# A change to a kernel

A Trainium2 kernel in raw Bass. Each change is traced through the code before it is run; then its result is given, and at the end why.

## The inputs

From the reference program:

~~~python
D_MODEL = 1024
BATCH = 1
SEQ = 256
DEPTH = 2
N_BRANCH = 4
HEAD_DIM = 64
BRANCH_WIDTH = D_MODEL // N_BRANCH
N_HEADS = BRANCH_WIDTH // HEAD_DIM
NORM_EPS = 1e-6
RW_DECAY_LORA = 64
RW_AAA_LORA = 64
RW_GATE_LORA = 128
RW_DECAY_SCALE = 0.606531
RW_LN_EPS = 64e-5
SB_BLOCK = 128
RET_CHUNK = 128
RET_GN_EPS = 1e-5
ROPE_BASE = 10000.0
CONV_WIDTH = 31
CONV_LN_EPS = 1e-5
D_FF = 2816
N_EXPERTS = 8
TOP_K = 2
D_FF_EXPERT = 1408
MOE_BLOCK = 256
RW_IN = 3 * BRANCH_WIDTH + RW_DECAY_LORA + RW_AAA_LORA + RW_GATE_LORA
SB_IN = 3 * BRANCH_WIDTH
RET_IN = 4 * BRANCH_WIDTH
CONV_IN = 2 * BRANCH_WIDTH
N_IN = RW_IN + SB_IN + RET_IN + CONV_IN
MIX_SPLITS = [RW_IN, RW_IN + SB_IN, RW_IN + SB_IN + RET_IN]
RW_SPLITS = [BRANCH_WIDTH, 2 * BRANCH_WIDTH, 3 * BRANCH_WIDTH,
             3 * BRANCH_WIDTH + RW_DECAY_LORA, 3 * BRANCH_WIDTH + RW_DECAY_LORA + RW_AAA_LORA]
DEPTH_2 = 1
N_HEADS_2 = 8
N_KV_GROUPS = 2
GROUP_SIZE = N_HEADS_2 // N_KV_GROUPS
CMP_STRIDE = 16
def setup_inputs(seed=0):
    out = dict(first_inputs(seed))
    for name, value in second_inputs(seed + 1).items():
        if name != "x":
            out[name + "_2"] = value
    return out
def setup_inputs(seed=0):
    import zlib
    import numpy as np
    out = dict(_drawn_inputs(seed))
    spreads = {}
    factors = {'rw_w2': 3.013,
     'rw_k_k': 15.136,
     'rw_ln_b': 8.0,
     'sb_q_norm': 3.072,
     'sb_k_norm': 2.737,
     'conv_b': 7.087,
     'conv_ln_b': 8.0,
     'q_norm_gain_2': 8.0,
     'k_norm_gain_2': 8.0,
     'cmp_b1_2': 8.0,
     'lru_ba_2': 64.0,
     'lru_bx_2': 45.236,
     'rel_bias_2': 5.845}
    for name, (base, spread) in spreads.items():
        noise = np.random.default_rng([zlib.crc32(name.encode()), seed]).standard_normal(out[name].shape)
        drawn = base * np.exp(spread * noise) if base else spread * noise
        out[name] = __import__('jax').numpy.asarray(drawn.astype(out[name].dtype))
    for name, factor in factors.items():
        out[name] = (out[name] * factor).astype(out[name].dtype)
    return out
~~~

## The kernel

This version passes the check below. Parts that the changes do not touch are left out, as marked.

~~~python
import concourse.bass as bass
import numpy as np
from concourse import mybir
F32 = mybir.dt.float32
U32 = mybir.dt.uint32
I32 = mybir.dt.int32
F32R = mybir.dt.float32r
ALU = mybir.AluOpType
ACT = mybir.ActivationFunctionType
AX = mybir.AxisListType
P = 128
T = 256
# ... lines 13 to 16 left out
RING = 11
HIS = 3
HD = 64
CH = 32
NCH = T // CH
# ... lines 22 to 25 left out
TAPS = 31
# ... lines 27 to 45 left out
PCOL = {}
# ... lines 47 to 55 left out
QCOL = {}
# ... lines 57 to 71 left out
EPS_COL = {"norm": 0, "sbq": 1, "rwln": 2, "gn": 3, "one": 4}
# ... lines 73 to 101 left out
    before = (same & (i[:, None] < i[None, :])).astype(np.float32)
    upto = (same & (i[:, None] <= i[None, :])).astype(np.float32)
# ... lines 104 to 106 left out
    put("eps", np.tile(np.array([NORM_EPS, NORM_EPS * HD, RW_LN_EPS, GN_EPS, 1.0, 0, 0, 0], np.float32), (P, 1)))
# ... lines 108 to 119 left out
    def done(self, engine, name=None, by=1):
        self.count[engine] += by
        if name:
            assert (self.section, name) not in self.steps, name
            self.steps[self.section, name] = (engine, self.count[engine])
        return self.sem[engine], by
    def after(self, name, section=None):
        engine, n = self.known[section or self.section, name] if self.known is not None else ("pe", 1)
        return self.sem[engine], n
def program(nc, dram, known):
    plan = Plan(nc, known)
    after, done = plan.after, plan.done
    blk_in = [nc.alloc_semaphore(f"block_in_slot{s}") for s in range(RING)]
    blk_used = nc.alloc_semaphore("blocks_used")
    sb = lambda name, *dims: nc.alloc_sbuf_tensor(name, [P, int(np.prod(dims))], F32)[:, :]
# ... lines 135 to 149 left out
    banks = {n: nc.alloc_psum_tensor(f"bank_{n}", [P, 512], F32)[:, :] for n in ("P0", "P1", "Z0", "Z1", "O", "C", "Y", "X")}
# ... lines 151 to 153 left out
    C = lambda name, i=0, n=None: col(cst, CCOL, name, i, n)
    eps = lambda name: C("eps", EPS_COL[name], 1)
# ... lines 156 to 204 left out
    cut.at = at
# ... lines 206 to 208 left out
    cut.at[0] = start + a * n
# ... lines 210 to 213 left out
    pe.matmul(out, hi, x_hi, start=start, stop=False, skip_group_check=True)
    pe.matmul(out, hi, x_lo, start=False, stop=False, skip_group_check=True)
    return pe.matmul(out, lo, x_hi, start=False, stop=stop, skip_group_check=True)
def load_blocks(env, sp, first, last):
    for n in range(first, last):
        if n >= RING:
            sp.wait_ge(env["blk_used"], n - RING + 1)
        sp.dma_start(env["ring"][:, n % RING, :], env["dram"]["stream"][n]).then_inc(env["blk_in"][n % RING], 16)
class Blocks:
# ... lines 223 to 225 left out
    def next(self):
        slot, r = (self.first + self.n) % RING, (self.first + self.n) // RING
        self.pe.wait_ge(self.env["blk_in"][slot], (r + 1) * 16)
        self.n += 1
        return self.env["ring"][:, slot, :]
    def col(self):
        return self.next().rearrange("p (k n) -> p k n", k=KD)
    def split(self, k=KD):
        slot, part = (self.first + self.n) % RING, self.splits % len(self.slots)
# ... lines 235 to 237 left out
        return (self.slots[part].rearrange("p (k n) -> p k n", k=k),
                self.env["ring_lo"][:, slot, :].rearrange("p (k n) -> p k n", k=k))
# ... lines 240 to 246 left out
class HiParts:
# ... lines 248 to 250 left out
        self.done = env["sem"]("blocks_hi_parts_written", section)
    def upto(self, count):
        env, a = self.env, self.a
        for i in range(self.n, min(count, len(self.blocks))):
            n = self.first + self.blocks[i]
            slot = n % RING
            a.wait_ge(env["blk_in"][slot], (n // RING + 1) * 16)
            if i >= len(self.slots):
                a.wait_ge(env["blk_used"], self.first + self.blocks[i - len(self.slots)] + 1)
            elif self.first:
                a.wait_ge(env["blk_used"], self.first)
            a.activation(self.slots[i % len(self.slots)], env["ring"][:, slot, :], ACT.Copy)\
             .then_inc(self.done, 1)
            self.n = i + 1
class LoParts:
# ... lines 266 to 269 left out
        self.done = env["sem"]("blocks_lo_parts_written", section)
    def upto(self, count):
        env, v = self.env, self.v
        for i in range(self.n, min(count, len(self.blocks))):
            slot = (self.first + self.blocks[i]) % RING
            v.wait_ge(self.hi_done, i + 1)
# ... lines 276 to 282 stand in the diff
    after, done, ident, C = env["after"], env["done"], env["ident"], env["C"]
    cut = carver(env)
    cut.at[0] = SPARE_AT
# ... lines 286 to 308 left out
def mix_section(env, layer):
    nc, dram, x, banks, h_hi, h_lo = (env[n] for n in ("nc", "dram", "x", "banks", "h_hi", "h_lo"))
    after, done, C, eps, ident, col, plan = (env[n] for n in ("after", "done", "C", "eps", "ident", "col", "plan"))
    first = MIX1_AT if layer else 0
    P0, P1, Z0, Z1, BO, BC, BY, BX = (banks[n] for n in ("P0", "P1", "Z0", "Z1", "O", "C", "Y", "X"))
    pair = lambda b: b.rearrange("p (j t) -> p j t", j=2)
    quad = lambda b: b.rearrange("p (j t) -> p j t", j=4)
    cut = carver(env)
    prm = env["params"][:, layer]
    R = lambda name, i=0, n=1: col(prm, PCOL, name, i, n)
# ... lines 319 to 321 left out
    KR = cut(2, NCH, 2, P)
    BK = cut(2, 2, NCH, P)
# ... lines 324 to 327 left out
    MT = cut(2, 4, P)
# ... lines 329 to 331 left out
    yT = MT[:, 0].rearrange("p a n -> p (a n)").rearrange("p (j t) -> p j t", j=2)
    cut.at[0] = region_at
# ... lines 334 to 337 left out
    cut.at[0] = max(cut.at[0], region_end)
# ... lines 339 to 343 left out
    rg, acc, scr = (cut(2, T) for _ in range(3))
# ... lines 345 to 348 left out
    assert cut.at[0] <= SPARE_AT, cut.at[0]
    cut.at[0] = SPARE_AT
    sbqn, sbkn = cut(2, T), cut(2, T)
# ... lines 352 to 358 stand in the diff
    mview = merged.rearrange("p k t -> p (k t)")
    rq, rkk, rqr, rkr = (mview[:, i * 512:(i + 1) * 512].rearrange("p (j t) -> p j t", j=2) for i in range(4))
    sqx = merged
# ... lines 362 to 368 left out
    def gpsimd(g):
# ... lines 370 to 372 left out
        if layer == 0:
            g.memset(KR, 0.0).then_inc(*done("pool"))
        g.memset(BK, 0.0).then_inc(*done("pool"))
        g.memset(u[:, :, 0:PAD], 0.0).then_inc(*done("pool", "zeroed"))
    def tensor(pe):
# ... lines 378 to 389 left out
        def project_values():
            for b in range(4):
                hi, lo = blocks.split(2)
                for i in range(2):
                    k = 2 * b + i
                    for a in range(TT2):
                        s = slice(a * P, (a + 1) * P)
                        mm = three_passes(pe, (P0, P1)[a], h_hi[:, k, s], h_lo[:, k, s], hi[:, i, :], lo[:, i, :],
# ... lines 398 to 403 left out
        for k in range(KD):
# ... lines 405 to 408 left out
            mm = pe.matmul(BX[:, 0:T], C("ones"), sqx[:, k, :], start=(k == 0), stop=(k == KD - 1))
        mm.then_inc(*done("pe", "ssx"))
        bank_of = [P0, P1]
        readers = {}
        def take(bank, reader):
            if bank.tensor.name in readers:
                pe.wait_ge(*after(readers[bank.tensor.name]))
            readers[bank.tensor.name] = reader
# ... lines 417 to 443 left out
        pe.matmul(BX, C("headones"), flat(scr), start=True, stop=True).then_inc(*done("pe", "kk_ss"))
# ... lines 445 to 456 left out
        pe.matmul(BC, C("headones"), flat(scr), start=True, stop=True).then_inc(*done("pe", "rkr_sum"))
# ... lines 458 to 463 left out
        take(BX, "sbq_rms")
        pe.wait_ge(*after("sbq_sq"))
        pe.matmul(BX, C("headones"), flat(sbo), start=True, stop=True).then_inc(*done("pe", "sbq_ss"))
        in_proj("conv_a")
        take(BX, "sbk_rms")
        pe.wait_ge(*after("sbk_sq"))
        pe.matmul(BX, C("headones"), flat(sbo), start=True, stop=True).then_inc(*done("pe", "sbk_ss"))
        in_proj("conv_b")
# ... lines 472 to 486 left out
        def apply(branch, y, ready):
            pe.wait_ge(*after(ready))
            w = [blocks.next(), blocks.next()]
            for q in range(4):
                bank = bank_of[turn[0] % 2]
                turn[0] += 1
                take(bank, f"applied_{branch}_{q}")
                for j in range(2):
                    d = 2 * q + j
                    for c in range(2):
                        mm = pe.matmul(bank[:, j * T:(j + 1) * T], w[c][:, d * P:(d + 1) * P], y[:, c, :],
                                       start=(c == 0), stop=(c == 1))
                        if c == 0:
                            blocks.release(mm)
                mm.then_inc(*done("pe", f"p_{branch}_{q}"))
            blocks.unreleased += 2
        def gram(c):
            z = Z0 if c % 2 == 0 else Z1
# ... lines 505 to 517 stand in the diff
            take(o, f"BK_{c}")
            for w in range(2):
                for j in range(2):
                    mm = pe.transpose(quad(o)[:, 2 * w + j, :], BK[:, w, j, c, :], ident)
# ... lines 522 to 526 left out
        def mt_of(g, k):
            return [G[:, 4 * g + i, 0, :] for i in range(4)] if k == 0 else [MT[:, k % 2, i, :] for i in range(4)]
        def squares(g, k):
# ... lines 530 to 535 left out
            for i in range(4):
                mm = pe.matmul(quad(BC)[:, i, :], mt[i], m[i], start=True, stop=True)
            mm.then_inc(*done("pe", f"p_M_{g}_{k}"))
            if k < 4:
                take(BX, f"MT_{g}_{k}")
                for i in range(4):
                    mm = pe.matmul(quad(BX)[:, i, :], m[i], mt[i], start=True, stop=True)
                mm.then_inc(*done("pe", f"p_MT_{g}_{k}"))
        def inverse(g, k):
# ... lines 545 to 547 left out
            for i in range(4):
                mm = pe.matmul(quad(BY)[:, i, :], M[:, k % 2, i, :], TI[:, 4 * g + i, :], start=True, stop=True)
# ... lines 550 to 585 left out
        take(Z1, "ret_std")
        pe.wait_ge(*after("ret_sq"))
        pe.matmul(Z1, C("headones"), flat(scr), start=True, stop=True).then_inc(*done("pe", "ret_ss"))
# ... lines 589 to 609 stand in the diff
            take(z, f"sb_sp_{hh}")
            pe.matmul(z[:, 0:T], sbk[b:b + HD, j, 0:P], sbq[b:b + HD, j, :], start=True, stop=False,
                      skip_group_check=True)
# ... lines 613 to 623 left out
        def scan_rhs(c):
            take(BC, f"rhs_{c}")
            if c:
                pe.wait_ge(*after(f"S_{c}"))
                for j in range(2):
                    pe.matmul(BC[:, 0:HD], KR[:, j, c, 0, :], S[:, c % 2, j, :], start=(j == 0), stop=False)
# ... lines 630 to 634 left out
        def scan_state(c):
            pe.wait_ge(*after(f"sa_{c}"))
            if c < NCH - 1:
                take(BC, f"S_{c + 1}")
                for j in range(2):
                    o = BC[:, (2 + j) * HD:(3 + j) * HD]
                    pe.matmul(o, BK[:, 0, j, c, :], sa, start=True, stop=False)
                    mm = pe.matmul(o, BK[:, 1, j, c, :], Vst[:, c, :], start=False, stop=True)
                mm.then_inc(*done("pe", f"p_S_{c + 1}"))
            y = BY[:, c * HD:(c + 1) * HD]
            if c:
                for j in range(2):
                    pe.matmul(y, KR[:, j, c, 1, :], S[:, c % 2, j, :], start=(j == 0), stop=False)
# ... lines 648 to 666 left out
        stream = gate_stream()
        def gate_products(count):
            for _ in range(count):
                next(stream)
# ... lines 671 to 675 left out
        for c in range(NCH):
            hh = c // 2
            scan_rhs(c)
# ... lines 679 to 692 stand in the diff
            take(bank, f"yT_{a}")
            pe.wait_ge(*after("yn"))
            for i in range(4):
                mm = pe.transpose(bank[0:HD, i * P:(i + 1) * P], yst[:, 4 * a + i, :], ident)
            mm.then_inc(*done("pe", f"p_yT_{a}"))
        gate_products(16)
        apply("rw", gg, "rw_out")
# ... lines 700 to 718 left out
        for q in range(4):
            pe.wait_ge(*after(f"sqx2_{q}"))
            for j in range(2):
                mm = pe.matmul(Z0[:, 0:T], C("ones"), sqx2[:, 2 * q + j, :], start=(q + j == 0), stop=(q + j == 4))
# ... lines 723 to 725 left out
    def scalar(a):
        def link(ins, name=None):
            ins.then_inc(*done("act", name))
            a.wait_ge(plan.sem["act"], plan.count["act"])
        def act(out, in_, func, name=None, **kw):
            link(a.activation(out, in_, func, **kw), name)
        hi = HiParts(env, a, first, MIX_SPLIT)
        if layer == 0:
            a.wait_ge(env["sem"]("early_constants_in", "load"), 16)
        act(small[:, 16:17], C("ones", 0, 1), ACT.Sqrt)
        for q in range(4):
            a.wait_ge(*(after(f"x_{q}", "dense") if layer else after(f"x_{2 * q + 1}", "load")))
            act(sqx[:, 2 * q:2 * q + 2, :], x[:, 2 * q:2 * q + 2, :], ACT.Square, f"sqx_{q}")
        hi.upto(2)
        a.wait_ge(*after("ssx"))
        act(az[:, 0:T], BX[:, 0:T], ACT.Sqrt, "x_rms", scale=1.0 / D, bias=eps("norm"))
# ... lines 742 to 747 left out
        for q in range(4):
            hi.upto(2 * q + 4)
            a.wait_ge(*after(f"p_rw_raw{q}"))
            act(praw[:, 2 * q:2 * q + 2, 1:T + 1], pair((P0, P1)[q % 2]), ACT.Copy, f"rw_raw{q}")
        hi.upto(10)
        a.wait_ge(*after("kkr"))
        act(scr, kk, ACT.Square, "kk_sq")
        hi.upto(12)
        a.wait_ge(*after("p_sbq_raw"))
        act(sbq, pair(P0), ACT.Copy, "sbq_raw")
        act(sbo, sbq, ACT.Square, "sbq_sq")
        act(pm[0:64, 4, :], pm[0:64, 4, :], ACT.Tanh, "lora_w_in")
        act(pm[:, 5, :], pm[:, 5, :], ACT.Tanh, "lora_g_th", scale=0.5)
        hi.upto(14)
        a.wait_ge(*after("p_sbk_raw"))
        act(sbk, pair(P1), ACT.Copy, "sbk_raw")
        a.wait_ge(*after("w0h"))
        a.wait_ge(*after("lora_w"))
        for j in range(2):
            act(sig[:, j, :], Z0[:, j * T:(j + 1) * T], ACT.Tanh, "thw" if j else None, scale=0.5, bias=w0h[:, j:j + 1])
        a.wait_ge(*after("lora_a"))
        for j in range(2):
            act(av[:, j, :], Z1[:, j * T:(j + 1) * T], ACT.Tanh, "tha" if j else None, scale=0.5,
                bias=w0h[:, 2 + j:3 + j])
        a.wait_ge(*after("kk_ss"))
        act(kn, pair(BX), ACT.Sqrt, "kk_norm")
        hi.upto(15)
        a.wait_ge(*after("cum"))
        act(eP, cumL, ACT.Exp, scale=-RW_SCALE)
        act(eN, cumL, ACT.Exp, scale=RW_SCALE)
        act(eM, prev, ACT.Exp, "decays", scale=-RW_SCALE)
        hi.upto(17)
        for i in range(2):
            a.wait_ge(*after(f"p_values_{i}"))
            act(values[:, :, i, :], pair((P0, P1)[i]), ACT.Copy, f"values_{i}")
        a.wait_ge(*after("lora_g"))
        act(gg, pair(BO), ACT.Copy, "g")
        for i, (name, out, b) in enumerate((("rq_raw", rq, P0), ("rk_raw", rkk, P1), ("rg", rg, P0))):
# ... lines 786 to 788 left out
        act(acc, rg, ACT.Tanh, "rg_th", scale=0.5)
        a.wait_ge(*after("sbq_ss"))
        act(sbqn, pair(BX), ACT.Sqrt, "sbq_rms", bias=eps("sbq"))
        act(sbo, sbk, ACT.Square, "sbk_sq")
        hi.upto(26)
        a.wait_ge(*after("p_conv_a"))
        act(u[:, :, PAD:PAD + T], pair(P1), ACT.Copy, "conv_a")
        a.wait_ge(*after("sbk_ss"))
        act(sbkn, pair(BX), ACT.Sqrt, "sbk_rms", scale=1.0 / HD, bias=eps("norm"))
        hi.upto(28)
        a.wait_ge(*after("p_conv_b"))
# ... lines 800 to 806 stand in the diff
            act(gates[:, slot, d:d + 2, :], pair((P1, P0)[gturn(q) % 2]), ACT.Tanh, f"gate_{q}", scale=0.5)
        gturn = lambda q: q if q < 8 else q + 8
        for c in range(NCH):
            hi.upto(28 + c)
            a.wait_ge(*after(f"p_BK_{c}"))
            act(BK[:, :, :, c, :], quad((BO, BC)[c % 2]).rearrange("p (w j) n -> p w j n", w=2), ACT.Copy, f"BK_{c}")
# ... lines 813 to 815 left out
        def m_copy(g, k):
            a.wait_ge(*after(f"p_M_{g}_{k}"))
            act(M[:, k % 2], quad(BC), ACT.Copy, f"M_{g}_{k}")
# ... lines 819 to 835 left out
        act(scr, rkk, ACT.Square, "ret_sq")
        m_copy(1, 2)
        hi.upto(43)
        a.wait_ge(*after("ret_ss"))
        act(rq, pair(Z1), ACT.Sqrt, "ret_std", scale=1.0 / HD, bias=eps("gn"))
# ... lines 841 to 871 stand in the diff
        a.wait_ge(*after("y_var"))
        act(small[:, 8:16], small[:, 0:8], ACT.Sqrt, "y_std", scale=1.0 / HD, bias=eps("rwln"))
        hi.upto(58)
# ... lines 875 to 881 left out
        act(small[:, 16:17], C("ones", 0, 1), ACT.Sqrt)
        for q in range(4):
            hi.upto(62 + 2 * q)
            a.wait_ge(*after(f"x_{q}"))
            act(sqx2[:, 2 * q:2 * q + 2, :], x[:, 2 * q:2 * q + 2, :], ACT.Square, f"sqx2_{q}")
# ... lines 887 to 890 left out
        act(az[:, 0:T], Z0[:, 0:T], ACT.Sqrt, "x2_rms", scale=1.0 / D, bias=eps("norm"))
        h_part("h2_hi", "h2")
    def vector(v):
        def link(ins, name=None):
            ins.then_inc(*done("dve", name))
            v.wait_ge(plan.sem["dve"], plan.count["dve"])
        tt = lambda out, a0, a1, op, name=None: link(v.tensor_tensor(out, a0, a1, op), name)
        ts = lambda out, a0, s1, s2, op0, op1=None, name=None: link(
            v.tensor_scalar(out, a0, s1, s2, op0) if op1 is None else v.tensor_scalar(out, a0, s1, s2, op0, op1), name)
        stt = lambda out, a0, s, a1, op0, op1, name=None: link(
            v.scalar_tensor_tensor(out=out, in0=a0, scalar=s, in1=a1, op0=op0, op1=op1), name)
        MUL, ADD, SUB, MAX = ALU.mult, ALU.add, ALU.subtract, ALU.max
        lo = LoParts(env, v, first, MIX_SPLIT)
        def h_part(name, hi_name, q):
            v.wait_ge(*after(f"{hi_name}_{q}"))
            k = slice(2 * q, 2 * q + 2)
            tt(h_lo[:, k, :], merged[:, k, :], h_hi[:, k, :].bitcast(F32), SUB, f"{name}_{q}")
        def normed(gain, name):
            link(v.reciprocal(az[:, 0:T], az[:, 0:T]))
            for k in range(KD):
                stt(merged[:, k, :], x[:, k, :], R(gain, k), az[:, 0:T], MUL, MUL, f"{name}_{k // 2}" if k % 2 else None)
# ... lines 912 to 918 left out
        ts(w0h, R("w0", 0, 4), 0.5, None, MUL, name="w0h")
        v.wait_ge(*after("praw_zeroed"))
        for q in range(4):
            lo.upto(2 * q + 4)
            v.wait_ge(*after(f"rw_raw{q}"))
            tt(scr, praw[:, 2 * q:2 * q + 2, 0:T], praw[:, 2 * q:2 * q + 2, 1:T + 1], SUB)
            for j in range(2):
                out = vv[:, j, :] if q == 2 else pm[:, 2 * q + j - (2 if q == 3 else 0), :]
                stt(out, scr[:, j, :], R("mu", 2 * q + j), praw[:, 2 * q + j, 1:T + 1], MUL, ADD,
# ... lines 928 to 959 left out
        for hh in range(4):
            lo.upto(18 + hh)
            j, b, c0 = hh // 2, (hh % 2) * HD, hh * CH
            tt(KR[b:b + HD, j, :, 0, c0:c0 + CH], chunks(kk, j, b), chunks(eM, j, b), MUL)
            tt(KR[b:b + HD, j, :, 1, c0:c0 + CH], chunks(pm, j, b), chunks(eP, j, b), MUL)
            tt(BK[b:b + HD, 0, j, :, c0:c0 + CH], chunks(kk, j, b), chunks(av, j, b), MUL)
            tt(BK[b:b + HD, 1, j, :, c0:c0 + CH], chunks(kp, j, b), chunks(eN, j, b), MUL,
# ... lines 967 to 978 left out
        ts(acc, acc, 0.5, 0.5, MUL, ADD)
        tt(rg, rg, acc, MUL, "rg_silu")
        def sb_norm(name, i):
            rms, raw = (sbqn, sbq) if name == "sbq" else (sbkn, sbk)
            if i == 0:
                v.wait_ge(*after(f"{name}_rms"))
            if i < 2:
                link(v.reciprocal(rms[:, i, :], rms[:, i, :]))
            else:
                stt(raw, raw, R("sb_q" if name == "sbq" else "sb_k"), rms, MUL, MUL, f"{name}_n")
        lo.upto(26)
        cos, sin = (C(n).unsqueeze(1).broadcast_to([P, 2, T]) for n in ("cos", "sin"))
        for raw, out, bank, swap, name in ((rq, rqr, BO, "swap_q", "rot_q"), (rkk, rkr, BC, "swap_k", "rot_k")):
            tt(out, raw, cos, MUL)
            v.wait_ge(*after(swap))
            tt(scr, pair(bank), sin, MUL, name)
            tt(out, out, scr, ADD, name + "_in")
        lo.upto(28)
        v.wait_ge(*after("conv_b"))
        stt(u[:, :, PAD:PAD + T], acc, 1.0, u[:, :, PAD:PAD + T], ADD, MUL)
        def taps(first, last):
            for k in range(first, last):
                for j in range(2):
                    w = R("dw", j * TAPS + k)
                    if k == 0:
                        ts(acc[:, j, :], u[:, j, 0:T], w, None, MUL)
                    else:
                        stt(acc[:, j, :], u[:, j, k:k + T], w, acc[:, j, :], MUL, ADD)
        for c in range(NCH):
            lo.upto(28 + c)
            v.wait_ge(*after(f"p_gram_{c}"))
            tt(G[:, c], quad((Z0, Z1)[c % 2]), C("grams").rearrange("p (a n) -> p a n", a=4), MUL, f"gram_{c}")
            if c % 4 == 3:
                g = c // 4
                v.wait_ge(*after(f"p_A_{g}"))
# ... lines 1014 to 1020 stand in the diff
        def mt_copy(g, k):
            v.wait_ge(*after(f"p_MT_{g}_{k}"))
            link(v.tensor_copy(MT[:, k % 2], quad(BX)), f"MT_{g}_{k}")
        def inverse_add(g, k):
            v.wait_ge(*after(f"p_TI_{g}_{k}"))
            t = TI[:, 4 * g:4 * g + 4, :]
            tt(t, t, quad(BY), ADD, f"TI_{g}_{k}")
# ... lines 1028 to 1035 left out
        def apply(branch, slot, banks2, pairs=range(4)):
            for q in pairs:
                v.wait_ge(*after(f"p_{branch}_{q}"))
                bank = pair(banks2[q % 2])
                last = branch == "rw"
                gt = gates[:, slot, 2 * q:2 * q + 2, :]
                out = merged[:, 2 * q:2 * q + 2, :]
                if branch == "ret":
                    stt(out, gt, 1.0, bank, ADD, MUL, f"applied_{branch}_{q}")
                else:
                    stt(scr, gt, 1.0, bank, ADD, MUL, f"applied_{branch}_{q}")
                    tt(out, out, scr, ADD, f"merged_{q}" if last else None)
                    if last and q:
                        h_part("m_lo", "m_hi", q - 1)
            if last:
                h_part("m_lo", "m_hi", 3)
# ... lines 1052 to 1057 left out
        for k in range(1, 5):
            inverse_add(0, k)
            lo.upto(37 + k)
            if k < 3:
                mt_copy(0, k + 1)
# ... lines 1063 to 1071 stand in the diff
        stt(rkk, pair(Z0), -1.0 / HD, rq, MUL, ADD, "ret_xc")
        inverse_add(1, 1)
        mt_copy(1, 2)
# ... lines 1075 to 1077 left out
        link(v.reciprocal(rq, rq))
        for j in range(2):
            stt(rkk[:, j, :], rkk[:, j, :], R("ret_gn", j), rq[:, j, :], MUL, MUL)
        tt(rg, rg, rkk, MUL, "ret_out")
        inverse_add(1, 2)
# ... lines 1083 to 1106 stand in the diff
            ts(rhsn, BC[:, 0:HD], -1.0, None, MUL, name=f"rhs_{c}")
            if c and c < NCH - 1:
                for j in range(2):
                    ts(Se[:, j, :], S[:, c % 2, j, :], dec[:, j, c:c + 1], None, MUL)
# ... lines 1111 to 1117 stand in the diff
                v.wait_ge(*after(f"sb_ln_{hh}"))
# ... lines 1119 to 1125 stand in the diff
                    o = BC[:, (2 + j) * HD:(3 + j) * HD]
                    d = dec[:, j, c:c + 1]
                    if c == 0:
# ... lines 1129 to 1134 stand in the diff
        link(v.tensor_reduce(small[:, 0:8], yst, AX.X, ADD))
        ts(small[:, 0:8], small[:, 0:8], 1.0 / HD, None, MUL)
        tt(yst, yst, small[:, 0:8].unsqueeze(2).broadcast_to([P, NCH, HD]), SUB)
        tt(ysq, yst, yst, MUL)
        link(v.tensor_reduce(small[:, 0:8], ysq, AX.X, ADD), "y_var")
        lo.upto(58)
# ... lines 1141 to 1147 stand in the diff
                src = (Z0, Z1)[a][0:HD, :].rearrange("p (c n) -> p c n", c=4)[:, :, hh * CH:(hh + 1) * CH]
                dst = yT[(hh % 2) * HD:(hh % 2 + 1) * HD, hh // 2, a * P:(a + 1) * P].rearrange("p (c t) -> p c t", c=4)
                link(v.tensor_copy(dst, src), f"yT_{a}" if hh == 3 else None)
        for j in range(2):
            ts(yT[:, j, :], yT[:, j, :], R("rw_ln_w", j), R("rw_ln_b", j), MUL, ADD)
# ... lines 1153 to 1159 stand in the diff
        for q in range(4):
            lo.upto(62 + 2 * q)
            v.wait_ge(*after(f"p_x_{q}"))
            xs = x[:, 2 * q:2 * q + 2, :]
            stt(xs, pair((P1, P0)[q % 2]), 0.5, xs, MUL, ADD, f"x_{q}")
# ... lines 1165 to 1181 left out
def gathered_sections(env):
    x, wt, parts, banks, rg, rt = (env[n] for n in ("x", "wt", "parts", "banks", "router_gain", "token_rms"))
    after, done, C, eps, ident, col, plan = (env[n] for n in ("after", "done", "C", "eps", "ident", "col", "plan"))
    P0, P1, Z0, Z1, BO, BC, BY, BX = (banks[n] for n in ("P0", "P1", "Z0", "Z1", "O", "C", "Y", "X"))
    QUAD = 4
    wide = lambda g: 256 if g < GROUPS - 1 else 128
    group_banks = (P0, P1)
    x_banks = (BO, BC, Z0, Z1)
    gain = lambda k: col(env["params"][:, 1], PCOL, "norm_ffn", k, 1)
    cut = carver(env)
# ... lines 1192 to 1211 left out
    cut.at[0] = PARAMS2_AT
# ... lines 1213 to 1215 left out
    tm_bank = lambda a, half: (BO, BC, BY, BX)[2 * a + half]
# ... lines 1217 to 1234 left out
    def routing_tensor(pe):
# ... lines 1236 to 1267 left out
        pe.matmul(Z0[:, 16:24], C("ones"), chosen[:, 1, :], start=False, stop=True).then_inc(*done("pe", "ranks"))
        pe.wait_ge(*after("parts"))
    def routing_scalar(a):
# ... lines 1271 to 1277 left out
        a.activation(rt, ss[:, 0, :], ACT.Sqrt, scale=1.0 / D, bias=eps("norm")).then_inc(*done("act", "token_root"))
# ... lines 1279 to 1284 left out
        for i in range(2):
            a.activation(vec[0:8, i, 0:VEC], (P0, P1)[i][0:8, 0:VEC], ACT.Copy).then_inc(*done("act", "vec" if i else None))
# ... lines 1287 to 1289 left out
    def routing_vector(v):
        def link(ins, name=None):
            ins.then_inc(*done("dve", name))
            v.wait_ge(plan.sem["dve"], plan.count["dve"])
        tt = lambda out, a0, a1, op, name=None: link(v.tensor_tensor(out, a0, a1, op), name)
        ts = lambda out, a0, s1, s2, op0, op1=None, name=None: link(
            v.tensor_scalar(out, a0, s1, s2, op0) if op1 is None else v.tensor_scalar(out, a0, s1, s2, op0, op1), name)
        stt = lambda out, a0, s, a1, op0, op1, name=None: link(
            v.scalar_tensor_tensor(out=out, in0=a0, scalar=s, in1=a1, op0=op0, op1=op1), name)
        MUL, ADD, SUB, MAX = ALU.mult, ALU.add, ALU.subtract, ALU.max
# ... lines 1300 to 1438 left out
        hi = HiParts(env, a, MOE_AT, range(EXPERTS * EXP_BLOCKS), slots=slots)
# ... lines 1440 to 1468 left out
    def vector(v):
        def link(ins, name=None):
            ins.then_inc(*done("dve", name))
            v.wait_ge(plan.sem["dve"], plan.count["dve"])
        tt = lambda out, a0, a1, op, name=None: link(v.tensor_tensor(out, a0, a1, op), name)
        ts = lambda out, a0, s1, s2, op0, op1=None, name=None: link(
            v.tensor_scalar(out, a0, s1, s2, op0) if op1 is None else v.tensor_scalar(out, a0, s1, s2, op0, op1), name)
        stt = lambda out, a0, s, a1, op0, op1, name=None: link(
            v.scalar_tensor_tensor(out=out, in0=a0, scalar=s, in1=a1, op0=op0, op1=op1), name)
        MUL, ADD, SUB, MAX = ALU.mult, ALU.add, ALU.subtract, ALU.max
        lo = LoParts(env, v, MOE_AT, range(EXPERTS * EXP_BLOCKS), slots=slots)
# ... lines 1480 to 1522 left out
    after, done, ident, plan = (env[n] for n in ("after", "done", "ident", "plan"))
# ... lines 1524 to 1526 left out
    cut = carver(env)
    cut.at[0] = SPARE_AT
# ... lines 1529 to 1570 left out
        hi = env["dense_hi_parts"]
# ... lines 1572 to 1578 left out
        lo = env["dense_lo_parts"]
# ... lines 1580 to 1597 left out
def overflow_section(env):
# ... lines 1599 to 1602 left out
    up_banks, Z0, Z1 = (banks["P0"], banks["P1"]), banks["Z0"], banks["Z1"]
# ... lines 1604 to 1608 left out
    cut = carver(env)
    h = cut(KD, T)
    cut.at[0] = env["overflow_at"]
# ... lines 1612 to 1615 left out
    def sync(sp):
        with sp.Fori(0, EXPERTS) as e:
            for n in range(EXP_BLOCKS):
# ... lines 1619 to 1621 left out
                sp.dma_start(w[:, n % SLOTS, :], env["dram"]["stream"][block]).then_inc(block_in[n % SLOTS], 16)
# ... lines 1623 to 1660 left out
    def scalar(a):
        with a.Fori(0, EXPERTS) as e:
            for g in range(GROUPS):
                a.wait_ge(groups_in, a.snap(e * GROUPS + (g + 1)))
                for t in range(TT2):
                    a.activation(sl[:, t, 0:wide(g)], up_banks[t][:, 0:wide(g)], ACT.Silu, scale=rt[:, t:t + 1]).then_inc(gated, 1)
# ... lines 1667 to 1689 left out
def second_section(env):
    nc, dram, x, banks, h_hi, h_lo = (env[n] for n in ("nc", "dram", "x", "banks", "h_hi", "h_lo"))
    after, done, C, eps, ident, col, plan = (env[n] for n in ("after", "done", "C", "eps", "ident", "col", "plan"))
    P0, P1, Z0, Z1, BO, BC, BY, BX = (banks[n] for n in ("P0", "P1", "Z0", "Z1", "O", "C", "Y", "X"))
    pair = lambda b: b.rearrange("p (j t) -> p j t", j=2)
    cut = carver(env)
    cut.at[0] = PARAMS2_AT
    prm = cut(QN)
    cut.at[0] = 0
    R = lambda name, i=0, n=1: col(prm, QCOL, name, i, n)
# ... lines 1700 to 1711 left out
    cut.at[0] = -(-cut.at[0] // 8) * 8
# ... lines 1713 to 1726 left out
    gn = cut(4, T)
# ... lines 1728 to 1739 left out
    cut.at[0] = tabs_at
# ... lines 1741 to 1766 left out
        def take(bank, reader):
            if bank.tensor.name in readers:
                pe.wait_ge(*after(readers[bank.tensor.name]))
            readers[bank.tensor.name] = reader
# ... lines 1771 to 1987 left out
        def link(ins, name=None):
            ins.then_inc(*done("act", name))
            a.wait_ge(plan.sem["act"], plan.count["act"])
        def act(out, in_, func, name=None, **kw):
            link(a.activation(out, in_, func, **kw), name)
        hi = env["second_hi_parts"]
# ... lines 1994 to 2066 left out
        for n, out, bias, lru_banks in (("r", ru, "ba", (Z0, Z1)), ("i", iu, "bx", (BC, BO))):
# ... lines 2068 to 2106 left out
    def vector(v):
        def link(ins, name=None):
            ins.then_inc(*done("dve", name))
            v.wait_ge(plan.sem["dve"], plan.count["dve"])
        tt = lambda out, a0, a1, op, name=None: link(v.tensor_tensor(out, a0, a1, op), name)
        ts = lambda out, a0, s1, s2, op0, op1=None, name=None: link(
            v.tensor_scalar(out, a0, s1, s2, op0) if op1 is None else v.tensor_scalar(out, a0, s1, s2, op0, op1), name)
        stt = lambda out, a0, s, a1, op0, op1, name=None: link(
            v.scalar_tensor_tensor(out=out, in0=a0, scalar=s, in1=a1, op0=op0, op1=op1), name)
        MUL, ADD, SUB, MAX = ALU.mult, ALU.add, ALU.subtract, ALU.max
        lo = env["second_lo_parts"]
# ... lines 2118 to 2164 left out
        y, z, z2, acc = (sp8[:, 4 * i:4 * i + 4] for i in range(1, 5))
# ... lines 2166 to 2241 left out
        for n in range(16):
# ... lines 2243 to 2247 left out
            if 1 <= n <= 8 and n % 2:
# ... lines 2249 to 2253 left out
                stt(tmp[:, j, :], tmp[:, j, :], 2.0, rec, MUL, MUL)
# ... lines 2255 to 2261 left out
        for i in range(2):
            v.wait_ge(*after("p_o_15" if i else "p_o_7"))
            tt(o[:, 2 * i:2 * i + 2, :], gn[:, 2 * i:2 * i + 2, :], pair((BO, BX)[i]), MUL, f"o_{i}")
        for name, gate in (("yb", mg), ("ya", mga)):
            for i in range(4):
                v.wait_ge(*after(f"p_{name}_{i}"))
                bank = pair((P1, P0)[i % 2])
                g2 = gate[:, 2 * i:2 * i + 2, :]
                out = sqx[:, 2 * i:2 * i + 2, :]
                if name == "yb":
                    stt(out, g2, 1.0, bank, ADD, MUL, f"yb_{i}")
                else:
                    stt(tmp[:, 0:2, :], g2, 1.0, bank, ADD, MUL, f"ya_{i}")
# ... lines 2275 to 2278 left out
        for i in range(4):
# ... lines 2280 to 2282 left out
            stt(xs, pair((P1, P0)[i % 2]), 0.5, xs, MUL, ADD, f"x_{i}")
# ... lines 2284 to 2288 left out
def _colblocks(w):
    n = w.shape[1] // P
    return w.reshape(KD, P, n, P).transpose(2, 1, 0, 3).reshape(n, P, D)
# ... lines 2292 to 2294 left out
def _rowblocks(w):
    return w.reshape(-1, P, D)
def _chans(a, n):
    return a.reshape(n, P).T
def lay_out(i):
    stream = []
    def expert(w1, w3, w2):
        a, b, c = _colblocks(w1), _colblocks(w3), _rowblocks(w2)
        for f in range(len(c)):
            stream.extend([a[f:f + 1], b[f:f + 1]])
            if f:
                stream.append(c[f - 1:f])
        stream.append(c[len(c) - 1:])
    for l in range(LAYERS):
        win = _colblocks(i["w_in"][l])
# ... lines 2310 to 2316 stand in the diff
        else:
            for e in range(EXPERTS):
                w1, w3, c = i["moe_w1"][0][e], i["moe_w3"][0][e], _rowblocks(i["moe_w2"][0][e])
                for kind, n in expert_order():
                    cols = slice(256 * n, min(256 * n + 256, FF_TILES * P))
                    stream.append(c[n:n + 1] if kind == "down" else
# ... lines 2323 to 2325 left out
    qb = _colblocks(w[:, 0:512][:, heads])
    kv = _colblocks(w[:, 512:1280])
    gnb = _colblocks(w[:, 1280:1792][:, heads])
    ub, glb = _colblocks(w[:, 1816:2328]), _colblocks(w[:, 2328:2840])
    ga, gb = _colblocks(w[:, 2840:3864]), _colblocks(w[:, 3864:4888])
    cw = i["cmp_w1_2"].reshape(2, 4, 4, P, 256).transpose(0, 1, 3, 2, 4).reshape(2, 4, P, D)
    vb = _wideblocks(np.concatenate([w[:, 896:1024], w[:, 1152:1280]], 1))
    br = _colblocks(np.concatenate([w[:, 1792:1816], np.zeros((D, P - 24), np.float32)], 1))
    stream += [kv[0:2], qb, kv[2:3], kv[4:5], vb, br, cw[0], gnb[0:2], cw[1], gnb[2:4], ub, glb, gb, ga,
               _rowblocks(i["w_proj_b_2"]), _rowblocks(i["w_proj_a_2"][heads]), _colblocks(i["w_out_2"])]
    stream = np.concatenate(stream, 0)
    prm = np.zeros((LAYERS, P, PN), np.float32)
    for l in range(LAYERS):
# ... lines 2339 to 2344 left out
        for name, key in (("w0", "rw_w0"), ("a0", "rw_a0"), ("k_k", "rw_k_k"), ("k_a", "rw_k_a"), ("r_k", "rw_r_k"),
                          ("rw_ln_w", "rw_ln_w"), ("rw_ln_b", "rw_ln_b"), ("ret_gn", "ret_gn"), ("conv_b", "conv_b"),
                          ("conv_ln_w", "conv_ln_w"), ("conv_ln_b", "conv_ln_b")):
# ... lines 2348 to 2350 left out
        put("dw", i["conv_dw"][l].reshape(TAPS, 2, P).transpose(2, 1, 0).reshape(P, 2 * TAPS))
# ... lines 2352 to 2366 left out
    for name, key in (("conv_b", "conv_b_2"), ("ba", "lru_ba_2"), ("bx", "lru_bx_2"), ("lambda", "lru_lambda_2")):
# ... lines 2368 to 2390 left out
def kernel(**inputs):
# ... lines 2392 to 2394 left out
    stream, prm, p2 = lay_out(i)
# ... lines 2396 to 2405 left out
~~~

## The check

Each version is built for the chip and then run in the instruction-level simulator with its race detector on. The run must end, and the outputs must be finite and agree with the reference within bounds. A version can fail by a data race, a semaphore race, a deadlock, NaN or inf, wrong values, a read of memory that it has not written, or a refusal by the build. The simulator fills memory that was never written with NaN and refuses most reads of bytes that still belong to an earlier tile. The race detector takes semaphore waits and drains, with what follows from them, as order. Queue order serves between TensorE's matmuls and transposes, except in the row-tile case below; on another engine it does not order a compute instruction's write after an earlier compute instruction's read, whatever the distance. It also counts as data races, when nothing orders them, two engines on one PSUM bank and 32-partition quadrant, reads included; two matmuls from different row tiles of one tiling mode into one bank and quadrant; and two Pool instructions in which different Q7 cores both read or both write the same 16 partitions, the cores being counted from each operand's start partition. A wait on an engine's compute instruction covers its earlier compute instructions. Most reads of SBUF or PSUM bytes last written under another tensor's name are refused, padding included.

## Change 1, to the kernel above

~~~diff
--- before.py
+++ after.py
@@ -276,7 +276,10 @@
             v.tensor_tensor(env["ring_lo"][:, slot, :], env["ring"][:, slot, :], self.slots[i % len(self.slots)].bitcast(F32),
                             ALU.subtract).then_inc(self.done, 1)
             self.n = i + 1
-MIX_SPLIT = [n for n in range(74) if n not in (42, 43, 44, 45, 60, 61, 64, 65)]
+GRAM_EXTRA = 3
+SCAN_STEPS = [7, 7, 7, 6, 7, 6, 6, 6]
+scan_steps = lambda c: 6 * c + sum(SCAN_STEPS[:c])
+MIX_SPLIT = [n for n in range(74) if n not in (42, 43, 52, 53, 60, 61, 64, 65)]
 SEC_SPLIT = [*range(11), 15, 16, 21, 22, *range(23, 47), *range(55, 63)]
 def load_section(env):
     nc, dram, x, ring, banks = env["nc"], env["dram"], env["x"], env["ring"], env["banks"]
@@ -352,7 +355,8 @@
     uflat, rflat = u.rearrange("p j t -> p (j t)"), rv.rearrange("p a t -> p (a t)")
     A1 = sbo.rearrange("p j t -> p (j t)").rearrange("p (i n) -> p i n", i=4)
     exz = vv.rearrange("p j t -> p (j t)")[:, 0:384]
-    at_ = uflat[:, 0:384]
+    at_ = sbqn.rearrange("p j t -> p (j t)")[:, 0:384]
+    conv_std = MT[:, 1].rearrange("p a n -> p (a n)")[:, 0:T]
     S = rflat[:, 0:256].rearrange("p (a j n) -> p a j n", a=2, j=2)
     Se = rflat[:, 256:384].rearrange("p (j n) -> p j n", j=2)
     rhsn, sa = rflat[:, 384:448], rflat[:, 448:512]
@@ -505,13 +509,14 @@
             take(z, f"gram_{c}")
             for w in range(2):
                 for j in range(2):
-                    mm = pe.matmul(z[:, w * T:(w + 1) * T], BK[:, w, j, c, :],
-                                   KR[:, j, c].rearrange("p w n -> p (w n)"), start=(j == 0), stop=(j == 1))
+                    own = slice(j * HD, (j + 1) * HD)
+                    mm = pe.matmul(quad(z)[:, 2 * w:2 * w + 2, own], BK[:, w, j, c, :], KR[:, j, c, :, own], start=True, stop=True)
             mm.then_inc(*done("pe", f"p_gram_{c}"))
             if c % 4 == 0:
                 take(BX, f"A_{c // 4}")
             for j in range(2):
-                mm = pe.matmul(quad(BX)[:, c % 4, :], KR[:, j, c, 0, :], BK[:, 0, j, c, :], start=(j == 0), stop=(j == 1))
+                own = slice(j * HD, (j + 1) * HD)
+                mm = pe.matmul(quad(BX)[:, c % 4, own], KR[:, j, c, 0, :], BK[:, 0, j, c, own], start=True, stop=True)
             if c % 4 == 3:
                 mm.then_inc(*done("pe", f"p_A_{c // 4}"))
             o = BO if c % 2 == 0 else BC
@@ -589,21 +594,22 @@
         inverse(1, 2)
         squares(1, 3)
         gate(15)
-        take(Z0, "conv_xc")
-        pe.wait_ge(*after("conv_y"))
-        for j in range(2):
-            mm = pe.matmul(Z0[:, 0:T], C("ones"), acc[:, j, :], start=(j == 0), stop=(j == 1))
-        mm.then_inc(*done("pe", "conv_sum"))
         inverse(1, 3)
         squares(1, 4)
-        take(Z1, "conv_std")
-        pe.wait_ge(*after("conv_sq"))
-        for j in range(2):
-            mm = pe.matmul(Z1[:, 0:T], C("ones"), scr[:, j, :], start=(j == 0), stop=(j == 1))
-        mm.then_inc(*done("pe", "conv_ss"))
         inverse(1, 4)
         apply("ret", rg, "ret_out")
-        apply("conv", acc, "conv_out")
+        def conv_sum():
+            take(BX, "conv_xc")
+            pe.wait_ge(*after("conv_y"))
+            for j in range(2):
+                mm = pe.matmul(BX[:, 0:T], C("ones"), acc[:, j, :], start=(j == 0), stop=(j == 1))
+            mm.then_inc(*done("pe", "conv_sum"))
+        def conv_squares():
+            take(BX, "conv_std")
+            pe.wait_ge(*after("conv_sq"))
+            for j in range(2):
+                mm = pe.matmul(BX[:, T:2 * T], C("ones"), scr[:, j, :], start=(j == 0), stop=(j == 1))
+            mm.then_inc(*done("pe", "conv_ss"))
         def sb_z(hh):
             z = Z0 if hh % 2 == 0 else Z1
             b, j = (hh % 2) * HD, hh // 2
@@ -679,14 +685,20 @@
             if c % 2 == 0:
                 sb_z(hh)
             gate_products(6)
+            if c == 2:
+                conv_sum()
+            if c == 3:
+                conv_squares()
             scan_sa(c)
             if c % 2 == 1:
                 sb_cum(hh)
-            gate_products(6)
+            gate_products(SCAN_STEPS[c])
             scan_state(c)
             if c % 2 == 1:
                 attend(hh, sbv, at_, f"sb_a_{hh}", f"sb_o_{hh}")
-        gate_products(16)
+            if c == 4:
+                apply("conv", acc, "conv_out")
+        gate_products(12)
         apply("sb", sbo, "sb_out")
         for a in range(2):
             bank = (Z0, Z1)[a]
@@ -800,7 +812,7 @@
         a.wait_ge(*after("rg_silu"))
         act(acc, pair(P0), ACT.Tanh, "conv_b", scale=0.5)
         def gate(q):
-            slot, d = (q // 4) % 2, 2 * (q % 4)
+            slot, d = (0, 1, 1, 0)[q // 4], 2 * (q % 4)
             a.wait_ge(*after(f"p_gate_{q}"))
             if q >= 8:
                 a.wait_ge(*after(f"applied_{('conv', 'ret')[slot]}_3"))
@@ -841,31 +853,34 @@
         m_copy(1, 3)
         hi.upto(44)
         gate(7)
-        a.wait_ge(*after("conv_xc"))
-        act(scr, acc, ACT.Square, "conv_sq")
         m_copy(1, 4)
-        a.wait_ge(*after("conv_ss"))
-        act(at_[:, 0:T], Z1[:, 0:T], ACT.Sqrt, "conv_std", scale=1.0 / T, bias=eps("gn"))
-        a.wait_ge(*after("conv_lin"))
-        act(scr, acc, ACT.Tanh, "conv_th", scale=0.5)
         for c in range(NCH):
             hh = c // 2
             if c % 2 == 0:
-                hi.upto(44 + 12 * c // 8)
+                hi.upto(44 + scan_steps(c) // 8)
                 a.wait_ge(*after(f"sb_z_{hh}"))
                 act(exz, (Z0, Z1)[hh % 2][:, 0:384], ACT.Abs)
                 act(exz, exz, ACT.Exp, scale=-1.0)
                 act(exz, exz, ACT.Ln, f"sb_ln_{hh}", bias=eps("one"))
             if c % 2 == 1:
-                hi.upto(44 + (12 * c + 6) // 8)
+                hi.upto(44 + (scan_steps(c) + 6) // 8)
                 a.wait_ge(*after(f"sb_cum_{hh}"))
                 if hh:
                     a.wait_ge(*after(f"sb_o_{hh - 1}"))
                 act(at_, (Z0, Z1)[hh % 2][:, 0:384], ACT.Exp, f"sb_a_{hh}")
-            if c not in (0, 4):
-                q = 8 + (c - 1 if c < 4 else c - 2)
+            if c == 4:
+                a.wait_ge(*after("conv_lin"))
+                act(scr, acc, ACT.Tanh, "conv_th", scale=0.5)
+            if c not in (0, 5):
+                q = 8 + (c - 1 if c < 5 else c - 2)
                 hi.upto(44 + 2 * (q - 7))
                 gate(q)
+            if c == 2:
+                a.wait_ge(*after("conv_xc"))
+                act(scr, acc, ACT.Square, "conv_sq")
+            if c == 3:
+                a.wait_ge(*after("conv_ss"))
+                act(conv_std, BX[:, T:2 * T], ACT.Sqrt, "conv_std", scale=1.0 / T, bias=eps("gn"))
         hi.upto(56)
         a.wait_ge(*after("sb_o_3"))
         act(sbo, pair(BO), ACT.Copy, "sb_out")
@@ -1014,7 +1029,7 @@
                 A = M[:, 0] if g == 0 else A1
                 tt(A, quad(BX), C("negstrict").unsqueeze(1).broadcast_to([P, 4, P]), MUL, f"A_{g}")
             lo.upto(29 + c)
-            taps(3 * c, 3 * c + 3)
+            taps(2 * c + min(c, GRAM_EXTRA), 2 * c + 2 + min(c + 1, GRAM_EXTRA))
         def inverse_start(g):
             tt(TI[:, 4 * g:4 * g + 4, :], G[:, 4 * g:4 * g + 4, 0, :], ident.unsqueeze(1).broadcast_to([P, 4, P]), ADD,
                f"TI_{g}_0")
@@ -1063,9 +1078,7 @@
             if k < 4:
                 ret_s(k)
                 sb_norm("sbq", k - 1)
-            taps(22 + 2 * k, min(24 + 2 * k, TAPS))
-        for j in range(2):
-            ts(acc[:, j, :], acc[:, j, :], 0.5, R("conv_b", j), MUL, ADD, name="conv_y" if j else None)
+            taps(14 + GRAM_EXTRA + 2 * k, 16 + GRAM_EXTRA + 2 * k)
         mt_copy(1, 1)
         lo.upto(42)
         v.wait_ge(*after("ret_sum"))
@@ -1083,24 +1096,12 @@
         mt_copy(1, 3)
         sb_norm("sbk", 1)
         lo.upto(44)
-        v.wait_ge(*after("conv_sum"))
-        for j in range(2):
-            stt(acc[:, j, :], Z0[:, 0:T], -1.0 / T, acc[:, j, :], MUL, ADD, "conv_xc" if j else None)
         inverse_add(1, 3)
-        v.wait_ge(*after("conv_std"))
-        link(v.reciprocal(at_[:, 0:T], at_[:, 0:T]))
-        for j in range(2):
-            stt(acc[:, j, :], acc[:, j, :], R("conv_ln_w", j), at_[:, 0:T], MUL, MUL)
-        for j in range(2):
-            ts(acc[:, j, :], acc[:, j, :], R("conv_ln_b", j), None, ADD, name="conv_lin" if j else None)
         inverse_add(1, 4)
         apply("ret", 1, (P1, P0), range(2))
         sb_norm("sbk", 2)
-        v.wait_ge(*after("conv_th"))
-        ts(scr, scr, 0.5, 0.5, MUL, ADD)
-        tt(acc, acc, scr, MUL, "conv_out")
         apply("ret", 1, (P1, P0), range(2, 4))
-        apply("conv", 0, (P1, P0))
+        scan_taps = 24 + GRAM_EXTRA
         for c in range(NCH):
             hh = c // 2
             v.wait_ge(*after(f"p_rhs_{c}"))
@@ -1111,7 +1112,16 @@
             if c % 2 == 0:
                 z = (Z0, Z1)[hh % 2][:, 0:384]
                 v.wait_ge(*after(f"sb_z_{hh}"))
-            lo.upto(44 + (12 * c + 6) // 8)
+            lo.upto(44 + (scan_steps(c) + 6) // 8)
+            if c < 2:
+                taps(scan_taps + 2 * c, min(scan_taps + 2 * c + 1, TAPS))
+            if c == 2:
+                for j in range(2):
+                    ts(acc[:, j, :], acc[:, j, :], 0.5, R("conv_b", j), MUL, ADD, name="conv_y" if j else None)
+            if c == 4:
+                v.wait_ge(*after("conv_th"))
+                ts(scr, scr, 0.5, 0.5, MUL, ADD)
+                tt(acc, acc, scr, MUL, "conv_out")
             v.wait_ge(*after(f"p_sa_{c}"))
             link(v.tensor_copy(sa, BC[:, HD:2 * HD]), f"sa_{c}")
             if c % 2 == 0:
@@ -1119,7 +1129,20 @@
                 stt(az, z, 0.0, exz, MAX, ADD, f"sb_sp_{hh}_raw")
                 for o in (0, T):
                     tt(az[:, o:o + P], az[:, o:o + P], C("strictT"), MUL, f"sb_sp_{hh}" if o else None)
-            lo.upto(44 + (12 * c + 12) // 8)
+            lo.upto(44 + scan_steps(c + 1) // 8)
+            if c < 2:
+                taps(min(scan_taps + 2 * c + 1, TAPS), min(scan_taps + 2 * c + 2, TAPS))
+            if c == 2:
+                v.wait_ge(*after("conv_sum"))
+                for j in range(2):
+                    stt(acc[:, j, :], BX[:, 0:T], -1.0 / T, acc[:, j, :], MUL, ADD, "conv_xc" if j else None)
+            if c == 3:
+                v.wait_ge(*after("conv_std"))
+                link(v.reciprocal(conv_std, conv_std))
+                for j in range(2):
+                    stt(acc[:, j, :], acc[:, j, :], R("conv_ln_w", j), conv_std, MUL, MUL)
+                for j in range(2):
+                    ts(acc[:, j, :], acc[:, j, :], R("conv_ln_b", j), None, ADD, name="conv_lin" if j else None)
             if c < NCH - 1:
                 v.wait_ge(*after(f"p_S_{c + 1}"))
                 for j in range(2):
@@ -1129,6 +1152,8 @@
                         ts(S[:, 1, j, :], o, d, None, MUL, name="S_1" if j else None)
                     else:
                         stt(S[:, (c + 1) % 2, j, :], o, d, Se[:, j, :], MUL, ADD, f"S_{c + 1}" if j else None)
+            if c == 4:
+                apply("conv", 0, (P1, P0))
         lo.upto(56)
         v.wait_ge(*after("p_y_7"))
         link(v.tensor_copy(yst, BY.rearrange("p (c v) -> p c v", c=NCH)), "y")
@@ -1141,7 +1166,7 @@
         v.wait_ge(*after("y_std"))
         link(v.reciprocal(small[:, 8:16], small[:, 8:16]))
         tt(yst, yst, small[:, 8:16].unsqueeze(2).broadcast_to([P, NCH, HD]), MUL, "yn")
-        apply("sb", 0, (P0, P1))
+        apply("sb", 1, (P0, P1))
         for a in range(2):
             v.wait_ge(*after(f"p_yT_{a}"))
             for hh in range(4):
@@ -1153,7 +1178,7 @@
         tt(yT, yT, bonus, ADD)
         tt(gg, gg, yT, MUL, "rw_out")
         lo.upto(60)
-        apply("rw", 1, (P1, P0))
+        apply("rw", 0, (P1, P0))
         if layer:
             tt(env["router_gain"], R("router", 0, 64).rearrange("p (k e) -> p k e", k=KD),
                R("norm_ffn", 0, 8).unsqueeze(2).broadcast_to([P, KD, EXPERTS]), MUL, "router_gain")
@@ -2310,7 +2335,7 @@
         wide = _wideblocks(np.concatenate([i["w_in"][l][:, 1536:1792], i["w_in"][l][:, 2304:2560]], 1))
         stream += [win[0:12], wide, win[14:18], win[20:26]]
         g, b = i["w_gate"][l], i["w_branch"][l]
-        stream += [_colblocks(g[3]), _colblocks(g[2]), _rowblocks(b[2]), _rowblocks(b[3]), _colblocks(g[1]),
+        stream += [_colblocks(g[3]), _colblocks(g[2]), _rowblocks(b[2]), _colblocks(g[1]), _rowblocks(b[3]),
                    _colblocks(g[0])[:6], _rowblocks(b[1]), _colblocks(g[0])[6:], _rowblocks(b[0]), _colblocks(i["w_out"][l])]
         if l == 0:
             expert(i["ffn_w1"][0], i["ffn_w3"][0], i["ffn_w2"][0])
~~~

### Trace

1. Hunks in order.
 - MIX_SPLIT drops 52, 53 instead of 44, 45; SCAN_STEPS and scan_steps are new.
 - at_ moves from u to sbqn; conv_std is a view of MT[:, 1].
 - gram and A write half-column outputs, each matmul with start and stop.
 - PE: conv sums leave Z0/Z1 for BX inside the scan; conv apply goes after c=4; gate steps change.
 - Act: gate slots become (0,1,1,0); conv activations go into the scan.
 - DVE: taps respread, conv chain into c=0..4, apply slots swapped.
 - lay_out: g[1] before b[3].

2. Does the stream match the split list? w_in takes 12+4+4+6 = 26 blocks, g[3] 26–33, g[2] 34–41, b[2] 42–43, g[1] 44–51, b[3] 52–53, g[0][:6] 54–59, b[1] 60–61, g[0][6:] 62–63, b[0] 64–65. The excluded set (42,43,52,53,60,61,64,65) is exactly the branch blocks.

3. Does the conv apply fetch at the right position? SCAN_STEPS sums to 52, so the loop runs 48+52 = 100 steps, plus 12 is 112 = 14 blocks. scan_steps is 0,13,26,39,51,64,76,88,100. After c=4, 64 steps = 8 blocks have been used, so the next two blocks are 52 and 53. The generator body is left out; the old program also crossed from the stream into `apply("sb", ...)` at a block boundary and came back with `gate_products(16)`, so that transition already exists.

4. Bank parity. gturn adds 8 from q=8 on; now only four applies precede gate 8, and four more precede gate 12. Both are even, so P1/P0 alternate as `(P1, P0)[gturn(q) % 2]` says. Seven gates then leave sb on P0, as written.

5. Gate slots. q 8–11 write slot 1 after `applied_ret_3`, q 12–15 slot 0 after `applied_conv_3`. DVE reads sb from 1, rw from 0. The two tables agree.

6. gram: KR for head hh fills columns hh*32, row pair j=hh//2, so j=0 owns columns 0–63 and j=1 owns 64–127; the rest is zero by memset. The dropped terms were zeros. The output quad(z)[:, 2w:2w+2, own] and KR[:, j, c, :, own] are both [128,2,64]. For A, BK's own columns carry the same split. The Trainium skill's PSUM page says first_mm clears bits over the bank but not data; each group here is one matmul, so the finished half survives, and both halves are written before DVE reads.

7. Taps. Gram loop: c=0 gives 0–3, c=1 3–6, c=2 6–9, c=3 9–11, c=7 17–19. k=1..4 give 19–21 up to 25–27. Scan c=0: 27, then 28; c=1: 29, then 30. All 31 occur once, in order, and conv_y follows at c=2. u must survive until c=1, while sb_a_0 is written at c=1; at_ is no longer in u, which removes that clash.

8. at_ in sbqn: the last sbqn read is the sbq_n stt at k=3. Act writes at_ after sb_cum_0, which uses sb_sp_0 from DVE, later than that stt. Reuse waits on sb_o_{hh-1}. No overlap remains.

9. conv_std in MT[:, 1]: the last MT slot-1 data is MT_1_3, read by squares(1,4) on PE. Act writes it after `conv_ss`, later on PE and later than DVE's conv_xc. yT is MT[:, 0]. Reads come after the write.

10. BX: `take(BX, "conv_xc")` waits for MT_1_3. Printed scan code uses BC, BY, BO, Z0, Z1, P0, P1. conv_squares takes after conv_xc and waits conv_sq; DVE has then finished BX, and Act reads only after conv_ss. No two engines meet in the bank. Z0/Z1: with the conv takes gone, sb_z(0) waits ret_xc and sb_z(1) waits ret_std, the true last readers.

11. scr and acc. conv_sq writes scr after conv_xc; PE reads it; conv_th writes after conv_lin, which follows conv_std, which follows conv_ss. DVE rewrites acc at conv_xc after conv_sum, and the gain after conv_std (Act later than its square). conv_th precedes conv_out; apply conv reuses scr on DVE only. Each edge is a wait.

12. Deadlock, c=2: PE sends p_gate_9 at step 31 (first phase ends at 31 inclusive), then waits conv_y. DVE issues conv_y before `p_sa_2`, needing lo 48; Act reaches hi 48 after sb_ln_1, index 47 needing block 46, done by step 24. conv_sum releases DVE's conv_xc, then Act squares. PE's second phase does not depend on that.

13. c=3: PE waits conv_sq (Act, c=2). Act does hi 50, then gate 10, whose last step 47 is in PE's second phase (45–50); that needs lo 49, done mid-c=3. Then conv_std releases DVE, conv_lin and S_4 follow. PE's scan_rhs(4) waits only afterward.

14. c=4: DVE lo 51 precedes the conv_th wait; Act does conv_th and then hi 52 (index 51 needs block 50, steps 48–55, within PE's first phase 51–56). conv_out precedes p_sa_4. PE's apply needs gate_10, gate_11 and conv_out; DVE's apply comes after S_5. Progress holds.

15. c=5..7: Act hi is 52; 53/54; 55/56. Index 52 needs block 51, index 53 block 54 (step 71), index 55 block 56 (step 87). DVE asks 52/53, 54/55, 55/56. Gate 12 ends at step 79 in c=6, gate 13 at 95 in c=7, where Act waits for them. In general PE needs 43+floor(s/8), and DVE supplies 44+floor(S/8) at each phase start, with at most 7 steps a phase.

16. Removed waits. PE no longer waits conv_out before sb_z(0), and DVE's sbk_n stt used to precede that. apply ret's takes reach only applied_ret_1, before `sb_norm("sbk", 2)`. The printed head of sb_z has no sbk_n wait; lines 613–623 and 671–675 are left out. The step is given the name `sbk_n`, as steps are that some other engine waits on, so a wait probably sits there, but this is not shown. Act's lost conv_lin wait is covered by sb_z_0, since PE has passed applied_ret_1, later on DVE.

17. No printed line yields a fault. The riskiest access is PE's read of sbk in sb_z(0), whose closing line is not visible; the riskiest new buffer is conv_std in MT[:, 1], closed by `a.wait_ge(*after("conv_ss"))`. Forecast: it should pass, with a data race on sbk as the main alternative.

Verdict before the run: it passes the check (chance of passing: 82 in 100).

### Result

The version passed the check.

## Why change 1 passed

A near version deadlocked:

~~~text
DeadlockException: Deadlock detected!
simulate(): machine quiescent with 21 timeline(s) still parked — deadlock:
  core 0 I-176: parked on SemWait { wait: SyncWait { sync_type: semaphore, id: 116, ant_name: Some("blocks_used"), wait_mode: sem_ge_imm, wait_value: Some(49), wait_reg: None }, receive_overhead_ns: 0 }
  core 0 I-2120: parked on SemWait { wait: SyncWait { sync_type: semaphore, id: 102, ant_name: Some("dve_steps"), wait_mode: sem_ge_imm, wait_value: Some(231), wait_reg: None }, receive_overhead_ns: 12 }
[cut]
~~~

From that version to this one (the hunks that bear on the fault; 3 others are left out):

~~~diff
--- before.py
+++ after.py
@@ -862,15 +864,9 @@
                 act(exz, exz, ACT.Ln, f"sb_ln_{hh}", bias=eps("one"))
             if c % 2 == 1:
-                hi.upto(44 + (12 * c + 6) // 8)
+                hi.upto(44 + (scan_steps(c) + 6) // 8)
                 a.wait_ge(*after(f"sb_cum_{hh}"))
                 if hh:
                     a.wait_ge(*after(f"sb_o_{hh - 1}"))
                 act(at_, (Z0, Z1)[hh % 2][:, 0:384], ACT.Exp, f"sb_a_{hh}")
-            if c == 2:
-                a.wait_ge(*after("conv_xc"))
-                act(scr, acc, ACT.Square, "conv_sq")
-            if c == 3:
-                a.wait_ge(*after("conv_ss"))
-                act(conv_std, BX[:, T:2 * T], ACT.Sqrt, "conv_std", scale=1.0 / T, bias=eps("gn"))
             if c == 4:
                 a.wait_ge(*after("conv_lin"))
@@ -880,4 +876,10 @@
                 hi.upto(44 + 2 * (q - 7))
                 gate(q)
+            if c == 2:
+                a.wait_ge(*after("conv_xc"))
+                act(scr, acc, ACT.Square, "conv_sq")
+            if c == 3:
+                a.wait_ge(*after("conv_ss"))
+                act(conv_std, BX[:, T:2 * T], ACT.Sqrt, "conv_std", scale=1.0 / T, bias=eps("gn"))
         hi.upto(56)
         a.wait_ge(*after("sb_o_3"))
@@ -1111,5 +1113,5 @@
                 z = (Z0, Z1)[hh % 2][:, 0:384]
                 v.wait_ge(*after(f"sb_z_{hh}"))
-            lo.upto(44 + (12 * c + 6) // 8)
+            lo.upto(44 + (scan_steps(c) + 6) // 8)
             if c < 2:
                 taps(scan_taps + 2 * c, min(scan_taps + 2 * c + 1, TAPS))
@@ -1128,5 +1130,5 @@
                 for o in (0, T):
                     tt(az[:, o:o + P], az[:, o:o + P], C("strictT"), MUL, f"sb_sp_{hh}" if o else None)
-            lo.upto(44 + (12 * c + 12) // 8)
+            lo.upto(44 + scan_steps(c + 1) // 8)
             if c < 2:
                 taps(min(scan_taps + 2 * c + 1, TAPS), min(scan_taps + 2 * c + 2, TAPS))
~~~

The tightest place is c = 2, where the scalar and vector queues wait on each other. DVE's `lo.upto` reaches 48 (32//8 = 4) before `conv_y`, and each low part waits `v.wait_ge(self.hi_done, i + 1)`, so Act must issue its 48th high part first. Act's `hi.upto` at c = 2 stops at 47; the 48th comes from `hi.upto(44 + 2 * (q - 7))` before `gate(9)`. That now stands ahead of `a.wait_ge(*after("conv_xc"))`. Placing the conv waits after the gate is what holds.

The near version put the `conv_xc` wait first. Its `lo.upto(44 + (12 * c + 12) // 8)` also gives 48 at c = 2, ahead of `conv_xc`. Act waited for DVE's `conv_xc`, DVE for Act's 48th high part. The parked `dve_steps` 231 is likely PE's wait for `S_3`; the message does not name it. PE has likely issued the scan steps of c = 0 to 2 (39, steps 0 to 38, by `SCAN_STEPS`; 36 by the near version's `12 * c`) and waits for `S_3`. Stream block 48 ends at step 39, so `blocks_used` cannot reach 49, which fits the loader at block 59 (59 − 11 + 1 = 49). The near version's scan step counts are not printed; with either count PE stops inside block 48. The deciding rule comes from the code: an in-order queue must not wait on a result that needs a later instruction of its own.

The trace in hindsight. The forecast was right. Step 12 decided it: "Act reaches hi 48 after sb_ln_1" is the order that the near version lacks; index 47 needs block 46, steps 16 to 23, as stated. Recounted and sound: steps 2 to 5, the taps of step 7, the steps sum of 52, and the thresholds of steps 13 to 15 (c = 5 to 7: Act 52; 53/54; 55/56). Steps 12, 14 and 15 take three high-part slots from `HIS = 3`, whose use is on left-out lines. Steps 3, 9 and 16 also lean on left-out lines, and steps 3 and 16 say so. The pass settles its doubt about `sbk` for the checker; the chip is not run.

To carry over. When a wait is moved into a loop in which one engine stages parts that another engine consumes in order, check on each trip that the producer's staging for that trip stands before any wait on a result the consumer computes after taking those parts.
